# A change to a kernel

A Trainium2 kernel in raw Bass. Each change is traced through the code before it is run; then its result is given, and at the end why.

## The inputs

From the reference program:

~~~python
D_MODEL = 1024
BATCH = 1
SEQ = 1024
DEPTH = 1
MLSTM_HEADS = 4
MLSTM_HEAD_DIM = 256
MLSTM_WIDTH = MLSTM_HEADS * MLSTM_HEAD_DIM
MLSTM_CHUNK = 64
CONV_WIDTH = 4
ATTN_GROUPS = ((128, 1), (512, 4), (2048, 16))
N_GROUPS = len(ATTN_GROUPS)
HEADS_PER_GROUP = 4
ATTN_HEAD_DIM = 128
ATTN_HEADS = N_GROUPS * HEADS_PER_GROUP
ATTN_QKV_WIDTH = ATTN_HEADS * ATTN_HEAD_DIM
ATTN_OUT_WIDTH = HEADS_PER_GROUP * ATTN_HEAD_DIM
ROPE_DIM = ATTN_HEAD_DIM // 4
ROPE_THETA = 500000.0
EPS = 1e-6
IN_SPLITS = (MLSTM_WIDTH, MLSTM_WIDTH, MLSTM_WIDTH, MLSTM_WIDTH, MLSTM_HEADS, MLSTM_HEADS,
             ATTN_QKV_WIDTH, ATTN_QKV_WIDTH, ATTN_QKV_WIDTH, ATTN_OUT_WIDTH, D_MODEL, D_MODEL)
IN_WIDTH = sum(IN_SPLITS)
kernel_name = 'hybrid_mlstm_dilated_attn_block'
_drawn_inputs = setup_inputs
def setup_inputs(seed: int = 0) -> dict:
    key = jax.random.key(seed)
    ks = jax.random.split(key, 20)
    f32 = jnp.float32
    def nrm(k, shape, s):
        return jax.random.normal(k, shape, f32) * s
    x = nrm(ks[0], (BATCH, SEQ, D_MODEL), 1.0)
    c = nrm(ks[1], (BATCH, D_MODEL), 1.0)
    positions = (jax.random.randint(ks[2], (BATCH, 1), 0, 1024) + jnp.arange(SEQ)[None, :]).astype(jnp.int32)
    w_ada = nrm(ks[3], (DEPTH, D_MODEL, 3 * D_MODEL), D_MODEL ** -0.5)
    b_ada = nrm(ks[4], (DEPTH, 3 * D_MODEL), 0.02)
    g_norm = 1.0 + nrm(ks[5], (DEPTH, D_MODEL), 0.02)
    w_in = nrm(ks[6], (DEPTH, D_MODEL, IN_WIDTH), D_MODEL ** -0.5)
    b_igate = nrm(ks[7], (DEPTH, MLSTM_HEADS), 0.1)
    b_fgate = 3.0 + 3.0 * jax.random.uniform(ks[8], (DEPTH, MLSTM_HEADS), f32)
    w_conv = nrm(ks[9], (DEPTH, CONV_WIDTH, MLSTM_WIDTH), CONV_WIDTH ** -0.5)
    b_conv = nrm(ks[10], (DEPTH, MLSTM_WIDTH), 0.02)
    w_q_mlstm = nrm(ks[11], (DEPTH, MLSTM_HEADS, MLSTM_HEAD_DIM, MLSTM_HEAD_DIM), MLSTM_HEAD_DIM ** -0.5)
    w_k_mlstm = nrm(ks[12], (DEPTH, MLSTM_HEADS, MLSTM_HEAD_DIM, MLSTM_HEAD_DIM), MLSTM_HEAD_DIM ** -0.5)
    g_mlstm_head = 1.0 + nrm(ks[13], (DEPTH, MLSTM_HEADS, MLSTM_HEAD_DIM), 0.02)
    skip_mlstm = 1.0 + nrm(ks[14], (DEPTH, MLSTM_WIDTH), 0.02)
    w_out_mlstm = nrm(ks[15], (DEPTH, MLSTM_WIDTH, D_MODEL), MLSTM_WIDTH ** -0.5)
    w_out_attn = nrm(ks[16], (DEPTH, ATTN_OUT_WIDTH, D_MODEL), ATTN_OUT_WIDTH ** -0.5)
    w_out = nrm(ks[17], (DEPTH, D_MODEL, D_MODEL), D_MODEL ** -0.5)
    g_final = 1.0 + nrm(ks[18], (D_MODEL,), 0.02)
    return {'x': x, 'c': c, 'positions': positions, 'w_ada': w_ada, 'b_ada': b_ada,
            'g_norm': g_norm, 'w_in': w_in, 'b_igate': b_igate, 'b_fgate': b_fgate,
            'w_conv': w_conv, 'b_conv': b_conv, 'w_q_mlstm': w_q_mlstm, 'w_k_mlstm': w_k_mlstm,
            'g_mlstm_head': g_mlstm_head, 'skip_mlstm': skip_mlstm, 'w_out_mlstm': w_out_mlstm,
            'w_out_attn': w_out_attn, 'w_out': w_out, 'g_final': g_final}
def setup_inputs(seed=0):
    import zlib
    import numpy as np
    out = dict(_drawn_inputs(seed))
    spreads = {}
    factors = {'g_norm': 3.55,
     'b_igate': 64.0,
     'b_conv': 5.349,
     'g_mlstm_head': 64.0,
     'skip_mlstm': 24.437,
     'g_final': 8.685}
    for name, (base, spread) in spreads.items():
        noise = np.random.default_rng([zlib.crc32(name.encode()), seed]).standard_normal(out[name].shape)
        drawn = base * np.exp(spread * noise) if base else spread * noise
        out[name] = __import__('jax').numpy.asarray(drawn.astype(out[name].dtype))
    for name, factor in factors.items():
        out[name] = (out[name] * factor).astype(out[name].dtype)
    return out
~~~

## The kernel

This version passes the check below. Parts that the changes do not touch are left out, as marked.

~~~python
from contextlib import ExitStack
import numpy as np
import concourse.bass as bass
from concourse import mybir
F32, F32R, I32 = mybir.dt.float32, mybir.dt.float32r, mybir.dt.int32
ACT, ALU, AX = mybir.ActivationFunctionType, mybir.AluOpType, mybir.AxisListType
P = 128
D = 1024
S = 1024
KT = D // P
HALF = 512
HEADS, DH = 4, 256
NCH = S // P
GROUPS = 3
DIL = (1, 4, 16)
ROPE, THETA = 32, 500000.0
EPS = 1e-6
NEG = -1e30
SCALE = 128.0 ** -0.5
KSCALE = DH ** -0.5
MAIN = 18
XA, VA, OA, QKV, ZA, ZB = 0, 2, 4, 6, 15, 17
TOKEN_BANKS = {VA: (2, 3, 4, 5), OA: (0, 1, 6, 7)}
AHEAD = 4
NADA = 5
PI = float(np.pi)
class Steps:
    def __init__(self, eng, sem, turn=0, per_turn=0):
        self.eng, self.sem, self.base, self.per, self.n = eng, sem, turn * per_turn, per_turn, 0
    def __call__(self, ins):
        self.n += 1
        ins.then_inc(self.sem, 1)
        self.eng.wait_ge(self.sem, self.base + self.n)
    def end(self):
        assert not self.per or self.n == self.per, self.n
def order(ap, g, lo=0, n=S):
    return ap[:, lo:lo + n].rearrange("p (u r) -> p r u", r=DIL[g])
def stored(ap, g, lo=0, n=S):
    d = DIL[g]
    return ap.rearrange("p (r u) -> p r u", r=d)[:, :, lo // d:(lo + n) // d]
def build(nc, a, out):
    with ExitStack() as top:
        def sem(name):
            return top.enter_context(nc.semaphore(name))
        def sb(name, shape, dt=F32, ctx=top):
            return ctx.enter_context(nc.sbuf_tensor(name, shape, dt))
        def dram(name, shape):
            return nc.dram_tensor(name, shape, F32, kind="Internal").ap()
        ps = top.enter_context(nc.psum_tensor("banks", [P, 8, HALF], F32))
# ... lines 50 to 59 left out
        zero = sb("zero", [P, 1])
# ... lines 61 to 84 left out
        w_in, um_out = [[sem(f"{n}{b}") for b in range(2)] for n in ("w_in", "um_out")]
        kept = [sem("kept0"), sem("kept1")]
        tile_in = [sem(f"tile_in{k}") for k in range(KT + HEADS)]
        w_split, pool_s, proj = sem("w_split"), sem("pool_split"), sem("proj")
# ... lines 89 to 92 left out
        def first_weights(sp, chunks):
            for q in chunks:
                if q >= 2:
                    sp.wait_ge(w_split, q + 1)
                sp.dma_start(ring["wraw"][:, q % 2, :], a["w_all"][q]).then_inc(w_in[q % 2], 16)
# ... lines 98 to 100 left out
        def _(sp):
            for stage in stages:
                stage["sync"](sp)
        @block.gpsimd
        def _(pool):
            for stage in stages:
                stage["gpsimd"](pool)
        @block.tensor
        def _(pe):
            for stage in stages:
                stage["tensor"](pe)
        @block.scalar
        def _(act):
            for stage in stages:
                stage["scalar"](act)
        @block.vector
        def _(dve):
            for stage in stages:
                stage["vector"](dve)
def buffers(sb, ctx, table):
    return {name: sb(name, shape, dt, ctx) for name, shape, dt in table}
RING = [("wraw", [P, 2, D], F32), ("whi", [P, 2, D], F32R), ("wlo", [P, 2, D], F32R)]
SETTING = [
# ... lines 124 to 131 left out
STREAM = [
# ... lines 133 to 135 left out
MIXING = [
# ... lines 137 to 150 left out
FINISHING = [
# ... lines 152 to 156 left out
def setup(nc, a, sem, ps, T):
    ident, zero, band, diag = T["ident"], T["zero"], T["band"], T["diag"]
# ... lines 159 to 168 left out
        (sem(n) for n in ("c_sig", "c_silu", "x_sq", "x_var", "x_ln", "x_norm", "x_turned"))
    x_kept = sem("x_kept")
    ms_ready, h_full, g_ready = (sem(n) for n in ("ms_ready", "h_full", "g_ready"))
    DVE_HIGH, DVE_LOW = (5, 7), (5, 6, 7)
    h_high = [sem("h_high_act"), sem("h_high_dve")]
    h_low = [sem("h_low_pool"), sem("h_low_dve")]
    def high_done(eng, k):
        on = k in DVE_HIGH
        eng.wait_ge(h_high[on], sum((j in DVE_HIGH) == on for j in range(k + 1)))
    def low_done(eng, k):
        on = k in DVE_LOW
        eng.wait_ge(h_low[on], sum((j in DVE_LOW) == on for j in range(k + 1)))
    dve_s, act_s, pool_s = sem("dve_setup"), sem("act_setup"), sem("pool_setup")
# ... lines 182 to 184 left out
        def load_ada(j):
            if j >= NADA:
                sp.wait_ge(ada_used, j - NADA + 1)
            src = a["w_ada_cols"][j] if j < 2 * KT else a["w_ada_gate"][(j - 2 * KT) * P:(j - 2 * KT + 1) * P, :]
            sp.dma_start(wada[:, j % NADA, :], src).then_inc(ada_in[j % NADA], 16)
# ... lines 190 to 209 left out
    def gpsimd(pool):
        nc.gpsimd.memset(zero[:], 0.0).then_inc(pool_s, 1)
        nc.gpsimd.memset(ident[:], 0.0).then_inc(pool_s, 1)
        nc.gpsimd.memset(band[:], 0.0).then_inc(pool_s, 1)
        nc.gpsimd.memset(diag[:], 0.0).then_inc(pool_s, 1)
        nc.gpsimd.memset(halfpi[:], PI / 2).then_inc(pool_s, 1)
        nc.gpsimd.memset(starts[:], 1.0).then_inc(pool_s, 1)
        nc.gpsimd.memset(mprev[:], 0.0).then_inc(pool_s, 1)
        pool.wait_ge(pool_s, 7)
        nc.gpsimd.affine_select(out=ident[:], in_=ident[:], compare_op=ALU.not_equal, fill=1.0, base=0,
                                pattern=[[-1, P]], channel_multiplier=1).then_inc(consts, 1)
        nc.gpsimd.affine_select(out=band[:, 0:P], in_=band[:, 0:P], compare_op=ALU.is_ge, fill=NEG, base=0,
                                pattern=[[1, P]], channel_multiplier=-1).then_inc(consts, 1)
        nc.gpsimd.affine_select(out=band[:, P:], in_=band[:, P:], compare_op=ALU.is_ge, fill=NEG, base=0,
                                pattern=[[-1, P]], channel_multiplier=1).then_inc(consts, 1)
        nc.gpsimd.affine_select(out=diag[:], in_=diag[:], compare_op=ALU.is_ge, fill=NEG, base=0,
                                pattern=[[-1, P]], channel_multiplier=1).then_inc(consts, 1)
        nc.gpsimd.memset(starts[:, 0::P], 0.0).then_inc(consts, 1)
        pool.wait_ge(consts, 5)
        nc.gpsimd.memset(diag[64:128, 0:64], NEG).then_inc(consts, 1)
        pool.wait_ge(consts, 6)
        pool.wait_ge(gw_in, 16)
        nc.gpsimd.tensor_tensor(gw_hi[:], gw_raw[:], zero[:].unsqueeze(2).broadcast_to([P, KT, P]), ALU.add).then_inc(gw_split, 1)
        pool.wait_ge(gw_split, 1)
        nc.gpsimd.tensor_tensor(gw_lo[:], gw_raw[:], gw_hi[:].bitcast(F32), ALU.subtract).then_inc(gw_split, 1)
        for k in [k for k in range(KT) if k not in DVE_LOW]:
            high_done(pool, k)
            nc.gpsimd.tensor_tensor(h_lo[:, k, :], xnT[:, k, :], h_hi[:, k, :].bitcast(F32), ALU.subtract).then_inc(h_low[0], 1)
    def scalar(act):
        for b in range(2):
            act.sem_inc(T["kept"][b], 1)
        A = nc.scalar.activation
# ... lines 242 to 265 left out
        for t in range(NCH):
            act.wait_ge(x_turned, t + 1)
            for h in range(2):
                A(xnT[:, 4 * h:4 * h + 4, t * P:(t + 1) * P], ps[:, 4 + 2 * (t % 2) + h, :].rearrange("p (k c) -> p k c", k=4),
                  ACT.Copy).then_inc(x_kept, 1)
        act.wait_ge(x_kept, 2 * NCH)
        for k in range(KT):
            act.wait_ge(ms_ready, k + 1)
            A(xnT[:, k, :], xnT[:, k, :], ACT.Identity, scale=ms[:, 0, k:k + 1], bias=ms[:, 1, k:k + 1]).then_inc(h_full, 1)
            if k not in DVE_HIGH:
                act.wait_ge(h_full, k + 1)
                A(h_hi[:, k, :], xnT[:, k, :], ACT.Copy).then_inc(h_high[0], 1)
        act.wait_ge(g_ready, 2)
        low_done(act, max(k for k in range(KT) if k not in DVE_LOW))
# ... lines 280 to 284 left out
    def vector(dve):
# ... lines 286 to 293 left out
        def modulation(k):
            for j in (2, 1):
                n = 2 * k + 2 - j
                dve.wait_ge(ada_in[n % NADA], 16 * (n // NADA + 1))
                if n:
                    dve.wait_ge(ada_used, n)
                v.tensor_tensor_reduce(crow[:, 2, :], wada[:, n % NADA, :], crow[:, 1, :], 1.0,
                                       bc[:, (j - 1) * KT + k:(j - 1) * KT + k + 1], ALU.mult, ALU.add, ms[:, j, k:k + 1])\
                    .then_inc(ada_used, 1)
            dve.wait_ge(ada_used, 2 * k + 2)
            v.scalar_tensor_tensor(ms[:, 0, k:k + 1], ms[:, 2, k:k + 1], 1.0, gn[:, k:k + 1], ALU.add, ALU.mult).then_inc(ms_ready, 1)
        def high(k):
            dve.wait_ge(h_full, k + 1)
            v.tensor_copy(h_hi[:, k, :], xnT[:, k, :]).then_inc(h_high[1], 1)
        def low(k):
            high_done(dve, k)
            v.tensor_tensor(h_lo[:, k, :], xnT[:, k, :], h_hi[:, k, :].bitcast(F32), ALU.subtract).then_inc(h_low[1], 1)
        dve.wait_ge(pos_in, 16)
        ang, kk, tmp = (angle[:, j, :] for j in range(3))
# ... lines 313 to 365 left out
        v.tensor_scalar(row(2), row(2), -1.0, None, ALU.mult).then_inc(rows_ready, 1)
        v.tensor_tensor(row(0), row(0), row(5), ALU.subtract).then_inc(rows_ready, 1)
        dve.wait_ge(rows_ready, 3)
        v.tensor_tensor(by_chunk(3), by_chunk(0), by_chunk(4)[:, :, P - 1:P].broadcast_to([HEADS, NCH, P]), ALU.add)\
# ... lines 370 to 374 left out
        pe.sem_inc(T["proj"], 4)
# ... lines 376 to 392 left out
    return {"sync": sync, "gpsimd": gpsimd, "tensor": tensor, "scalar": scalar, "vector": vector}
def three_pass(t_, out, w_hi, w_lo, x_hi, x_lo, first, last):
    t_.matmul(out, w_hi, x_hi, start=first, stop=False)
    t_.matmul(out, w_hi, x_lo, start=False, stop=False)
    return t_.matmul(out, w_lo, x_hi, start=False, stop=last)
def mix(nc, a, sem, ps, T):
    ident, zero, band, diag, h_hi, h_lo = (T[n] for n in ("ident", "zero", "band", "diag", "h_hi", "h_lo"))
    rows_d, r1_d, wi_d, stat_d, coef_d, um_d, ua_d = (T[n] for n in ("rows_d", "r1_d", "wi_d", "stat_d", "coef_d", "um_d", "ua_d"))
    w_in, um_out, kept, w_split, pool_s, proj = (T[n] for n in ("w_in", "um_out", "kept", "w_split", "pool_s", "proj"))
    out_used, masked, p_kept, pv_kept, ua_done, ua_out = (T[n] for n in ("out_used", "masked", "p_kept", "pv_kept", "ua_done", "ua_out"))
    wraw, whi, wlo, qa, num1 = (T["kept_on"][n] for n in ("wraw", "whi", "wlo", "qa", "num1"))
    v1, og, hp, hc, gr, turn, cv, sg, xc, wqk, ew, dec, wqk_lo, qm, num2, fold, sw, kw, cst, hin, hnb, small, vr, vt, sm, pT, nm, st, ct, cw, \
        hpa, cosT, sinT = T["mixing"].values()
    DVE_STEPS = 68
    xc_hi, xc_lo, wqk_hi = T["xc_hi"], T["xc_lo"], T["wqk_hi"]
    M0, M1, M2, A0, A1, A2 = (ps[:, b, :] for b in range(2, 8))
    og_flat = og[:].rearrange("p c e -> p (c e)")
    szb = og_flat[:, 0:S]
    num = [cv[:], num1[:], num2[:]]
    cb = [qm[:, 0, :], qm[:, 1, :], vt[:].rearrange("p c q -> p (c q)")]
    tn = [turn[:, b, 3:3 + S] for b in range(2)]
    summed, o_sig = sem("summed"), sem("o_sig")
    fold_out, fold_split = sem("fold_out"), sem("fold_split")
    xc_high_done, xc_split, wqk_split = sem("xc_high_done"), sem("xc_split"), sem("wqk_split")
    hp_in, ready, gr_in, hc_turned, hc_done = (T["hp_in"], *(sem(n) for n in ("mix_ready", "gr_in", "hc_turned", "hc_done")))
    conv_done, conv_sig, xc_done, e_in, dec_in, wqk_in = (sem(n) for n in ("conv_done", "conv_sig", "xc_done", "e_in", "dec_in", "wqk_in"))
    e_arg, e_exp, qk_out, qk_kept = (sem(n) for n in ("e_arg", "e_exp", "qk_out", "qk_kept"))
    sk_out, sw_done, num_out, inter_kept, num_kept, gated = (sem(n) for n in ("sk_out", "sw_done", "num_out", "inter_kept", "num_kept", "gated"))
    squares, upd_out, state_done, var_done, ln_done, normed = (sem(n) for n in ("squares", "upd_out", "state_done", "var_done", "ln_done", "normed"))
    out_turned, z_sig, um_done, dve_s, act_s = (sem(n) for n in ("out_turned", "z_sig", "um_done", "dve_mix", "act_mix"))
    roped, v_turned, v_kept, score_out, max_done = (sem(n) for n in ("roped", "v_turned", "v_kept", "score_out", "max_done"))
    exp_done, p_turned, pv_out = (sem(n) for n in ("exp_done", "p_turned", "pv_out"))
    stat_out = [sem(f"stat_out{g}") for g in range(GROUPS)]
    ct_in, ct_arg, ct_exp, cw_done, coef_out = (sem(n) for n in ("ct_in", "ct_arg", "ct_exp", "cw_done", "coef_out"))
    cb_in = [sem(f"cb_in{g}") for g in range(GROUPS)]
    def stat_dest(g):
        if g == 0:
            return [(st[:, 0], stat_d[0].rearrange("(c p) w -> p c w", p=P))]
        if g == 1:
            x = stat_d[1].rearrange("(b p r) w -> r p b w", p=P, r=4)
            return [(st[:, 1, 2 * r:2 * r + 2, :], x[r]) for r in range(4)]
        x = stat_d[2].rearrange("(u c h) w -> h u c w", c=NCH, h=2)
        return [(st[64 * h:64 * h + 64, 2], x[h]) for h in range(2)]
    STATS = (1, 4, 2)
    def sync(sp):
        ahead = a["w_all"][AHEAD:AHEAD + HEADS * MAIN].rearrange("(i n) p c -> i n p c", n=MAIN)
        def weigh_groups(i):
            for g in range(GROUPS):
                sp.wait_ge(stat_out[g], i * (16 * STATS[g]) + 16 * STATS[g])
            sp.dma_start(ct[:].rearrange("p g c w -> p g (c w)"), stat_d.rearrange("g (p c) w -> p g (c w)", c=NCH)).then_inc(ct_in, 16)
            sp.wait_ge(cw_done, i + 1)
            sp.dma_start(coef_d.rearrange("g (p c) -> p g c", c=NCH), cw[:, 2]).then_inc(coef_out, 16)
            sp.wait_ge(coef_out, i * 16 + 16)
            for g in range(GROUPS):
                if g == 2:
                    sp.wait_ge(pv_kept, i * 12 + 13)
                sp.dma_start(cb[g], coef_d[g:g + 1, :].broadcast_to([P, S])).then_inc(cb_in[g], 16)
        for b in range(2):
            sp.sem_inc(um_out[b], 16)
        sp.sem_inc(ua_out, 16)
        with sp.Fori(0, HEADS) as i:
            sp.wait_ge(normed, i + 1)
            sp.dma_start(wqk[:], a["w_qk"][bass.ds(i, 1)].rearrange("o p j k e -> (o p) j k e")).then_inc(wqk_in, 16)
            sp.dma_start(gr[:], rows_d[bass.ds(i, 1)].rearrange("o q (c p) -> (o q c) p", p=P)).then_inc(gr_in, 16)
            sp.dma_start(ew[:].rearrange("p c t -> p (c t)"), r1_d[bass.ds(i, 1), :].broadcast_to([P, S])).then_inc(e_in, 16)
            sp.dma_start(dec[:], wi_d[bass.ds(i, 1), :].broadcast_to([P, NCH])).then_inc(dec_in, 16)
            for n in range(MAIN):
                if n == 16:
                    weigh_groups(i)
                b = (n + AHEAD) % 2
                sp.wait_ge(w_split, i * MAIN + (n + AHEAD + 1))
                sp.dma_start(wraw[:, b, :], ahead[bass.ds(i, 1), n].rearrange("o p c -> (o p) c")).then_inc(w_in[b], 16)
                if n in (11, 14, 15):
                    g = (11, 14, 15).index(n)
                    sp.wait_ge(exp_done, i * 24 + 8 * g + 8)
                    for src, dst in stat_dest(g):
                        sp.dma_start(dst, src).then_inc(stat_out[g], 16)
            for q in range(2):
                sp.wait_ge(um_done, i * 2 + q + 1)
                sp.dma_start(um_d[bass.ds(i, 1), q].rearrange("o p s -> (o p) s"), xc[:, q, :]).then_inc(um_out[q], 16)
            sp.wait_ge(ua_done, i + 2)
            sp.dma_start(ua_d[bass.ds(i, 1)].rearrange("o p s -> (o p) s"), szb).then_inc(ua_out, 16)
    def gpsimd(pool):
        pool.sem_inc(w_split, 2)
        with pool.Fori(0, HEADS) as i:
            for n in range(MAIN):
                raw, hi, lo = wraw[:, n % 2, :], whi[:, n % 2, :], wlo[:, n % 2, :]
                pool.wait_ge(proj, i * 2 * MAIN + 2 * n + 2)
                pool.wait_ge(w_in[n % 2], (i * (MAIN // 2) + n // 2 + 1) * 16)
                nc.gpsimd.tensor_tensor(hi, raw, zero[:].broadcast_to([P, D]), ALU.add).then_inc(pool_s, 1)
                pool.wait_ge(pool_s, i * MAIN + n + 1)
                nc.gpsimd.tensor_tensor(lo, raw, hi.bitcast(F32), ALU.subtract).then_inc(w_split, 1)
                if n == 3:
                    pool.wait_ge(wqk_in, (i + 1) * 16)
                    pool.wait_ge(ua_done, i + 1)
                    flat = lambda w: w[:].rearrange("p j k e -> p (j k e)")
                    nc.gpsimd.tensor_tensor(flat(wqk_hi), flat(wqk), zero[:].broadcast_to([P, D]), ALU.add).then_inc(wqk_split, 1)
                    pool.wait_ge(wqk_split, i * 2 + 1)
                    nc.gpsimd.tensor_tensor(flat(wqk_lo), flat(wqk), flat(wqk_hi).bitcast(F32), ALU.subtract).then_inc(wqk_split, 1)
    def blocks(g, tile):
        return 2 if (g == 0 and tile > 0) or (g == 1 and tile % 2 == 1) else 1
    def tensor(pe):
        t_ = nc.tensor
        with pe.Fori(0, HEADS) as i:
            def project(n, h):
                pe.wait_ge(w_split, i * MAIN + n + 3)
                pe.wait_ge(kept[h], i * MAIN + n + 1)
                for k in range(KT):
                    mm = three_pass(t_, ps[:, h, :], whi[:, n % 2, k * P:(k + 1) * P], wlo[:, n % 2, k * P:(k + 1) * P],
                                    h_hi[:, k, h * HALF:(h + 1) * HALF], h_lo[:, k, h * HALF:(h + 1) * HALF],
                                    k == 0, k == KT - 1)
                mm.then_inc(proj, 1)
            def chunk_kept(n):
                for h in range(2):
                    pe.wait_ge(kept[h], i * MAIN + n + 2)
            def project_tokens(n, h):
                pe.wait_ge(w_split, i * MAIN + n + 3)
                if n == VA and h == 0:
                    pe.wait_ge(out_used, i * 4 + 4)
                    pe.wait_ge(masked, i * 24 + 1)
                if n == OA and h == 0:
                    pe.wait_ge(kept[0], i * MAIN + XA + 3)
                    pe.wait_ge(kept[1], i * MAIN + XA + 3)
                if n == OA and h == 1:
                    pe.wait_ge(p_kept, i * 12 + 1)
# ... lines 518 to 520 left out
                if n in (VA + 1, OA + 1):
                    pe.wait_ge(kept[h], i * MAIN + n + 1)
                for c in range(4 * h, 4 * h + 4):
                    to = ps[:, TOKEN_BANKS[n // 2 * 2][c // 2], (c % 2) * DH:(c % 2 + 1) * DH]
                    for j in range(KT // 2):
                        k = n % 2 * (KT // 2) + j
                        w = slice(j * DH, (j + 1) * DH)
                        mm = three_pass(t_, to, h_hi[:, k, c * P:(c + 1) * P], h_lo[:, k, c * P:(c + 1) * P],
                                        whi[:, n % 2, w], wlo[:, n % 2, w], j == 0, j == KT // 2 - 1)
                mm.then_inc(proj, 1)
            def fold_weights():
                pe.wait_ge(wqk_split, i * 2 + 2)
                pe.wait_ge(p_kept, i * 12 + 1)
                pe.wait_ge(pv_kept, i * 12 + 1)
                for a_ in range(2):
                    for e in range(2):
                        cols = slice(a_ * P, (a_ + 1) * P)
                        mm = three_pass(t_, A1[:, a_ * DH:(a_ + 1) * DH], wqk_hi[:, 0, e, cols], wqk_lo[:, 0, e, cols],
                                        wqk_hi[:, 1, e, :], wqk_lo[:, 1, e, :], e == 0, e == 1)
                mm.then_inc(fold_out, 1)
            def head_q():
                pe.wait_ge(fold_split, i * 2 + 2)
                pe.wait_ge(xc_split, i * 2 + 2)
                pe.wait_ge(kept[0], i * MAIN + VA + 3)
                pe.wait_ge(out_used, i * 4 + 4)
                for j in range(4):
# ... lines 547 to 553 left out
            def scores_and_keys(c):
                pe.wait_ge(qk_kept, i * 4 + 6)
                if c:
                    pe.wait_ge(sw_done, i * 16 + 2 * c)
                cs = slice(c * P, (c + 1) * P)
                for d in range(2):
                    t_.matmul(M0[:, 0:P], xc[:, d, cs], qm[:, d, cs], start=(d == 0), stop=(d == 1))
                for d in range(2):
                    mm = t_.transpose(M0[:, P + d * P:P + (d + 1) * P], xc[:, d, cs], ident[:])
                mm.then_inc(sk_out, 1)
            def numerator(c):
                if c == 0:
                    pe.wait_ge(summed, i * 4 + 2)
                pe.wait_ge(sw_done, i * 16 + 2 * c + 2)
                if c:
                    pe.wait_ge(state_done, i * 14 + 2 * c)
                t_.matmul(M1[:, 0:DH + 1], sw[:, c % 2, :], v1[:, c, 0:DH + 1], start=True, stop=True)
                for d in range(2):
                    mm = t_.matmul(M2[:, 0:DH + 1], qm[:, d, c * P:(c + 1) * P], cst[:, d, :], start=(d == 0), stop=(d == 1))
                mm.then_inc(num_out, 1)
            def state_update(c):
                pe.wait_ge(num_kept, i * 8 + c + 2)
                for d in range(2):
                    mm = t_.matmul((M1, M2)[d][:, 0:DH + 1], kw[:, c % 2, d * P:(d + 1) * P], v1[:, c, 0:DH + 1],
                                   start=True, stop=True)
                mm.then_inc(upd_out, 1)
            def turn_output():
                pe.wait_ge(normed, i + 2)
                for j in range(4):
                    if j == 3:
                        pe.wait_ge(out_used, i * 4 + 5)
                    for c in range(4):
                        mm = t_.transpose((M0, M1, M2, M0)[j][:, c * P:(c + 1) * P],
                                          og[:, 4 * (j % 2) + c, (j // 2) * P:(j // 2 + 1) * P], ident[:])
                    mm.then_inc(out_turned, 1)
            def turn_values(g):
                chunk_kept(8 + 3 * g)
                pe.wait_ge(p_kept, i * 12 + 4 * g + 1)
                pe.wait_ge(pv_kept, i * 12 + 4 * g + 1)
                for j in range(2):
                    for c in range(4):
                        k = 4 * j + c
                        mm = t_.transpose((A1, A2)[j][:, c * P:(c + 1) * P], tn[g % 2][:, k * P:(k + 1) * P], ident[:])
                    mm.then_inc(v_turned, 1)
# ... lines 598 to 653 left out
    def scalar(act):
        A = nc.scalar.activation
        act.sem_inc(qk_kept, 2)
        act.sem_inc(pv_kept, 1)
        with act.Fori(0, HEADS) as i:
            def keep(n, h):
                act.wait_ge(proj, i * 2 * MAIN + 2 * n + h + 5)
                src, fn = ps[:, h, :], ACT.Copy
                tok = slice(h * HALF, (h + 1) * HALF)
                if n < 2:
                    if n == 1 and h == 0:
                        act.wait_ge(ua_done, i + 1)
                    dst = tn[n][:, tok]
                elif n < QKV:
                    if n == VA and h == 0:
                        act.wait_ge(T["rows_ready"], 3)
                    if n == OA and h == 0:
                        act.wait_ge(ua_out, (i + 1) * 16)
                    if n == OA + 1:
                        act.wait_ge(summed, i * 4 + h + 1)
                    b = TOKEN_BANKS[n // 2 * 2][2 * h]
                    src = ps[:, b:b + 2, :].rearrange("p b (c e) -> p (b c) e", e=DH)
                    dst = tn[h].rearrange("p (c e) -> p c e", e=DH) if n % 2 else (v1, og)[n // OA][:, 4 * h:4 * h + 4, 0:DH]
                elif n < ZA:
                    g, j = (n - QKV) // 3, (n - QKV) % 3
                    dst = stored(tn[g % 2] if j == 2 else qa[:, g % 2, j, :], g, h * HALF, HALF)
                    src = src.rearrange("p (u r) -> p r u", r=DIL[g])
                elif n < ZB:
                    if n == ZA and h == 0:
                        act.wait_ge(roped, i * 6 + 6)
                    if n == ZA + 1 and h == 0:
                        act.wait_ge(um_done, i * 2 + 1)
                    dst = sg[:, tok]
                else:
                    if h == 0:
                        act.wait_ge(out_used, i * 4 + 8)
                    dst = szb[:, tok]
                A(dst, src, fn).then_inc(kept[h], 1)
            def o_sigmoid(h):
                act.wait_ge(summed, i * 4 + h + 3)
                part = og[:, 4 * h:4 * h + 4, :]
                A(part, part, ACT.Sigmoid).then_inc(o_sig, 1)
            def z_sigmoid(n):
                act.wait_ge(kept[0], i * MAIN + n + 2)
                act.wait_ge(kept[1], i * MAIN + n + 2)
                if n > ZA:
                    act.wait_ge(um_done, i * 2 + n - ZA)
                A(tn[1], szb if n == ZB else sg[:], ACT.Sigmoid).then_inc(z_sig, 1)
            def conv_sigmoid(q):
                act.wait_ge(conv_done, i * 2 + q + 1)
                if q:
                    act.wait_ge(xc_done, i * 2 + 1)
                A(sg[:], cv[:], ACT.Sigmoid).then_inc(conv_sig, 1)
            def xc_high(q):
                act.wait_ge(xc_done, i * 2 + q + 1)
                A(xc_hi[:, q, :], xc[:, q, :], ACT.Copy).then_inc(xc_high_done, 1)
            def fold_high():
                act.wait_ge(fold_out, i + 1)
                A(fold[:, 0].rearrange("p d e -> p (d e)"), A1, ACT.Copy, scale=KSCALE).then_inc(fold_split, 1)
            def head_keep():
                for j in range(4):
                    e, h = j // 2, j % 2
                    act.wait_ge(qk_out, i * 4 + j + 1)
                    A(qm[:, e, h * HALF:(h + 1) * HALF], (M0, M1)[h], ACT.Copy).then_inc(qk_kept, 1)
            def intra_weights():
                act.wait_ge(e_arg, i + 1)
                act.wait_ge(hc_turned, i + 1)
                A(hc[:, 0, :], A2[:, 0:NCH], ACT.Copy).then_inc(hc_done, 1)
                A(hc[:, 1:4, :], A2[:, NCH:4 * NCH].rearrange("p (q c) -> p q c", q=3), ACT.Exp).then_inc(hc_done, 1)
                act.wait_ge(dec_in, (i + 1) * 16)
                A(dec[:], dec[:], ACT.Exp).then_inc(hc_done, 1)
                act.wait_ge(hc_done, i * 3 + 3)
                for c in range(NCH):
                    ins = A(ew[:, c, :], ew[:, c, :], ACT.Exp, bias=hc[:, 0, c:c + 1])
                ins.then_inc(e_exp, 1)
            def inter(c):
                act.wait_ge(num_out, i * 8 + c + 1)
                act.wait_ge(num_kept, i * 8 + c + 1)
                if c:
                    act.wait_ge(squares, i * 8 + c)
                A(hin[:], M2[:, 0:DH + 1], ACT.Copy, scale=hc[:, 1, c:c + 1]).then_inc(inter_kept, 1)
                act.wait_ge(gated, i * 8 + c + 1)
                A(hin[:, 0:DH], og[:, c, :], ACT.Square, accum_out=vr[:, 0, c:c + 1]).then_inc(squares, 1)
            def rstd():
                act.wait_ge(var_done, i + 1)
                A(vr[:, 2, :], vr[:, 1, :], ACT.Ln).then_inc(act_s, 1)
                act.wait_ge(act_s, i + 1)
                A(vr[:, 3, :], vr[:, 2, :], ACT.Exp, scale=-0.5).then_inc(ln_done, 1)
            def attend(g, x):
                if x >= 2:
                    s = x - 2
                    act.wait_ge(pv_out, i * 12 + 4 * g + s + 1)
                    A(num[g][:, 2 * P * s:2 * P * (s + 1)], A2[:, 0:2 * P], ACT.Copy).then_inc(pv_kept, 1)
                if x < 4:
                    act.wait_ge(max_done, i * 12 + 4 * g + x + 1)
                    for u in range(2):
                        b = blocks(g, 2 * x + u)
                        A(sm[:, x % 2, u, 0:b * P], sm[:, x % 2, u, 0:b * P], ACT.Exp, bias=nm[:, x % 2, u:u + 1],
                          accum_out=st[:, g, 2 * x + u, 1:2]).then_inc(exp_done, 1)
            for n in range(MAIN):
                c, g = n - 7, (n - 9) // 3
                keep(n, 0)
                if n == 2:
                    conv_sigmoid(0)
                if n == 3:
                    xc_high(1)
                    fold_high()
                    intra_weights()
                if n == 5:
                    head_keep()
                if 0 <= c < NCH:
                    inter(c)
                if n >= 9:
                    attend(g, 2 * (n - 9 - 3 * g))
                if n == ZB:
                    act.wait_ge(ct_arg, i + 1)
                    A(cw[:, 1], cw[:, 1], ACT.Exp).then_inc(ct_exp, 1)
                if n == QKV:
                    o_sigmoid(0)
                keep(n, 1)
                if n == QKV:
                    o_sigmoid(1)
                if n == 2:
                    conv_sigmoid(1)
                    xc_high(0)
                if n == 14:
                    rstd()
                if n >= ZA:
                    z_sigmoid(n)
                if n >= 9:
                    attend(g, 2 * (n - 9 - 3 * g) + 1)
    def vector(dve):
        v = nc.vector
        ones = v.memset(v1[:, :, DH:DH + 2], 1.0)
        ones.then_inc(ready, 1)
        v.memset(turn[:, :, 0:3], 0.0).then_inc(ready, 1)
        for s, k in ((num_kept, 1), (normed, 1), (p_kept, 1)):
            dve.sem_inc(s, k)
        dve.wait_ge(hp_in, 16)
        dve.wait_ge(ready, 2)
        with dve.Fori(0, HEADS) as i:
            step = Steps(dve, dve_s, i, DVE_STEPS)
            def chunk_kept(n):
                for h in range(2):
                    dve.wait_ge(kept[h], i * MAIN + n + 2)
            def conv(q):
                chunk_kept(q)
# ... lines 801 to 811 left out
            def conv_gate(q):
                dve.wait_ge(conv_sig, i * 2 + q + 1)
                dve.wait_ge(um_out[q], (i + 1) * 16)
                v.tensor_tensor(xc[:, q, :], cv[:], sg[:], ALU.mult).then_inc(xc_done, 1)
            def xc_low(q):
                dve.wait_ge(xc_high_done, i * 2 + q + 1)
                v.tensor_tensor(xc_lo[:, q, :], xc[:, q, :], xc_hi[:, q, :].bitcast(F32), ALU.subtract).then_inc(xc_split, 1)
            def fold_low():
                dve.wait_ge(fold_split, i * 2 + 1)
                v.scalar_tensor_tensor(fold[:, 1].rearrange("p d e -> p (d e)"), A1, KSCALE,
                                       fold[:, 0].rearrange("p d e -> p (d e)").bitcast(F32), ALU.mult, ALU.subtract).then_inc(fold_split, 1)
            def intra_args():
                dve.wait_ge(e_in, (i + 1) * 16)
                v.tensor_tensor(ew[:], ew[:], band[:, 0:P].unsqueeze(1).broadcast_to([P, NCH, P]), ALU.add).then_inc(e_arg, 1)
            def add_half(n, h):
                dve.wait_ge(kept[h], i * MAIN + n + 2)
                part = (v1, og)[n // OA][:, 4 * h:4 * h + 4, 0:DH]
                v.tensor_tensor(part, part, tn[h].rearrange("p (c e) -> p c e", e=DH), ALU.add).then_inc(summed, 1)
            def rope(n):
                g, j = (n - QKV) // 3, (n - QKV) % 3
# ... lines 832 to 842 left out
            def weigh(c):
                dve.wait_ge(sk_out, i * 8 + c + 1)
                if c == 0:
                    dve.wait_ge(e_exp, i + 1)
                v.tensor_tensor(sw[:, c % 2, :], M0[:, 0:P], ew[:, c, :], ALU.mult).then_inc(sw_done, 1)
                v.tensor_scalar(kw[:, c % 2, :], M0[:, P:P + DH], hc[:, 3, c:c + 1], None, ALU.mult).then_inc(sw_done, 1)
            def head_out(c):
                if c == 0:
                    dve.wait_ge(o_sig, i * 2 + 2)
                dve.wait_ge(inter_kept, i * 8 + c + 1)
                if c:
# ... lines 854 to 862 left out
            def state(c):
                dve.wait_ge(upd_out, i * 7 + c + 1)
                for d in range(2):
                    v.scalar_tensor_tensor(cst[:, d, :], cst[:, d, :], dec[:, c:c + 1], (M1, M2)[d][:, 0:DH + 1],
                                           ALU.mult, ALU.add).then_inc(state_done, 1)
            def head_norm():
                dve.wait_ge(squares, i * 8 + 8)
                v.tensor_scalar(vr[:, 1, :], vr[:, 0, :], 1.0 / DH, EPS, ALU.mult, ALU.add).then_inc(var_done, 1)
                for q in range(2):
                    v.tensor_scalar(xc[:, q, :], xc[:, q, :], hp[:, q, 5:6], None, ALU.mult)
                dve.wait_ge(ln_done, i + 1)
                step(v.tensor_tensor(vr[:, 4, :], vr[:, 3, :], vr[:, 3, :], ALU.mult))
                step(v.tensor_tensor(vr[:, 4, :], vr[:, 4, :], vr[:, 1, :], ALU.mult))
                step(v.tensor_scalar(vr[:, 4, :], vr[:, 4, :], -0.5, 1.5, ALU.mult, ALU.add))
                step(v.tensor_tensor(vr[:, 5, :], vr[:, 4, :], vr[:, 3, :], ALU.mult))
                v.tensor_tensor(og[:], og[:], vr[:, 5, :].unsqueeze(2).broadcast_to([P, NCH, DH]), ALU.mult).then_inc(normed, 1)
            def head_scaled():
                for j in range(4):
                    q, h = j // 2, j % 2
                    dve.wait_ge(out_turned, i * 4 + j + 1)
                    part = xc[:, q, h * HALF:(h + 1) * HALF]
                    v.scalar_tensor_tensor(part, (M0, M1, M2, M0)[j], hp[:, q, 6:7], part, ALU.mult, ALU.add).then_inc(out_used, 1)
            def silu_za(q):
                dve.wait_ge(z_sig, i * 3 + q + 1)
                step(v.tensor_tensor(sg[:], sg[:], tn[1], ALU.mult))
                if q == 0:
                    dve.wait_ge(out_used, i * 4 + 8)
                v.tensor_tensor(xc[:, q, :], xc[:, q, :], sg[:], ALU.mult).then_inc(um_done, 1)
# ... lines 891 to 915 left out
            def weigh_groups():
# ... lines 917 to 920 left out
                step(v.tensor_tensor(top, top, mx[:, 2, :], ALU.max))
                v.tensor_tensor(ex, mx, top.unsqueeze(1).broadcast_to([P, GROUPS, NCH]), ALU.subtract).then_inc(ct_arg, 1)
                dve.wait_ge(ct_exp, i + 1)
                step(v.tensor_tensor(pr, ex, dn, ALU.mult))
                step(v.tensor_tensor(cw[:, 3, 1, :], pr[:, 0, :], pr[:, 1, :], ALU.add))
                step(v.tensor_tensor(cw[:, 3, 1, :], cw[:, 3, 1, :], pr[:, 2, :], ALU.add))
                step(v.reciprocal(cw[:, 3, 2, :], cw[:, 3, 1, :]))
                v.tensor_tensor(wt, ex, cw[:, 3, 2, :].unsqueeze(1).broadcast_to([P, GROUPS, NCH]), ALU.mult).then_inc(cw_done, 1)
            def scale_group(g):
                if g == 2:
                    dve.wait_ge(pv_kept, i * 12 + 13)
                dve.wait_ge(cb_in[g], (i + 1) * 16)
                step(v.tensor_tensor(stored(num[g], g), stored(num[g], g), order(cb[g], g), ALU.mult))
            def merge_groups():
                for g in (0, 1):
                    scale_group(g)
                step(v.tensor_tensor(order(num[0], 1), order(num[0], 1), stored(num[1], 1), ALU.add))
                scale_group(2)
                step(v.tensor_tensor(order(num[0], 2), order(num[0], 2), stored(num[2], 2), ALU.add))
                dve.wait_ge(z_sig, i * 3 + 3)
                step(v.tensor_tensor(szb, szb, tn[1], ALU.mult))
                v.tensor_tensor(szb, szb, num[0], ALU.mult).then_inc(ua_done, 1)
# ... lines 943 to 984 left out
def gates_at(m):
    return 2 * m if m < 2 else 4 * m - 2
def branches_at(m):
    return 4 + 4 * m if m < KT - 1 else 4 * KT - 2
def merge(nc, a, sem, ps, T):
    h_hi, h_lo, um_d, ua_d, mg_d, zero = (T[n] for n in ("h_hi", "h_lo", "um_d", "ua_d", "mg_d", "zero"))
    w_in, um_out, kept, tile_in, w_split, pool_s, proj = (T[n] for n in ("w_in", "um_out", "kept", "tile_in", "w_split", "pool_s", "proj"))
# ... lines 992 to 994 left out
    raw, whi, wlo, qa, mg = (T["kept_on"][n] for n in ("wraw", "whi", "wlo", "qa", "num1"))
    b_raw, b_hi, b_lo, raw_lo = (T[n] for n in ("b_raw", "b_hi", "b_lo", "raw_lo"))
    KA = HEADS
    KB = KT + KA
    Q0 = HEADS * MAIN
    SPLIT0, PROJ0 = 2 + Q0, 4 + 2 * Q0
    GATES_DONE = PROJ0 + 2 * (gates_at(KT - 1) + 2)
    dve_s, sig_done = sem("dve_merge"), T["sig_done"]
    width = lambda l: KA * P if l >= 4 and l % 2 == 1 and (l >= 28 or l % 4 == 1) else D
    def sync(sp):
        ahead = a["w_all"][Q0 + 5:Q0 + 29].rearrange("(t j) p c -> t j p c", j=8)
        def load(l):
            sp.wait_ge(w_split, Q0 + l + 1)
            sp.dma_start(raw[:, l % 2, 0:width(l)], a["w_all"][Q0 + l, :, 0:width(l)]).then_inc(w_in[l % 2], 16)
        sp.wait_ge(um_out[0], 16 * HEADS + 16)
        sp.wait_ge(um_out[1], 16 * HEADS + 16)
        sp.wait_ge(ua_out, 16 * HEADS + 16)
        for k in range(KT):
            sp.dma_start(b_raw[:, k, :], um_d[k // 2, k % 2]).then_inc(tile_in[k], 16)
        load(4)
        for k in range(KT, KB):
            sp.dma_start(b_raw[:, k, :], ua_d[k - KT]).then_inc(tile_in[k], 16)
        with sp.Fori(0, KT // 2 - 1) as t:
            for l in range(5, 13):
                sp.wait_ge(w_split, t * 8 + (Q0 + l + 1))
                sp.dma_start(raw[:, l % 2, 0:width(l)], ahead[bass.ds(t, 1), l - 5, :, 0:width(l)].rearrange("o p c -> (o p) c"))\
                  .then_inc(w_in[l % 2], 16)
        load(29)
        load(30)
        sp.wait_ge(proj, GATES_DONE)
        for k in range(KT):
            sp.dma_start(raw_lo[:, k, :], a["w_out"][k * P:(k + 1) * P, :]).then_inc(tile_in[k], 16)
        load(31)
    def gpsimd(pool):
        def split(l, at):
            n = width(l)
            pool.wait_ge(proj, 2 * at + (PROJ0 - 2))
            pool.wait_ge(w_in[l % 2], 8 * at + (8 * (Q0 - l % 2) + 16))
            nc.gpsimd.tensor_tensor(whi[:, l % 2, 0:n], raw[:, l % 2, 0:n], zero[:].broadcast_to([P, n]), ALU.add).then_inc(pool_s, 1)
            pool.wait_ge(pool_s, at + (Q0 + 1))
            nc.gpsimd.tensor_tensor(wlo[:, l % 2, 0:n], raw[:, l % 2, 0:n], whi[:, l % 2, 0:n].bitcast(F32), ALU.subtract)\
              .then_inc(w_split, 1)
        for l in range(4):
            split(l, l)
        with pool.Fori(0, KT // 2 - 1) as t:
            for j in range(8):
                split(4 + j, t * 8 + (4 + j))
        for l in range(28, 32):
            split(l, l)
    def tensor(pe):
        def product(l, at, j, bank_free, k0, kn, x_hi, x_lo, x_done=None):
            pe.wait_ge(w_split, at + (SPLIT0 + 1))
            for h in range(2):
                bank_free(h)
                for k in range(kn):
                    if x_done is not None and h == 0:
                        pe.wait_ge(x_done, k0 + k + 1)
                    mm = three_pass(nc.tensor, ps[:, 2 * j + h, :], whi[:, l % 2, k * P:(k + 1) * P], wlo[:, l % 2, k * P:(k + 1) * P],
                                    x_hi[:, k0 + k, h * HALF:(h + 1) * HALF], x_lo[:, k0 + k, h * HALF:(h + 1) * HALF],
                                    k == 0, k == kn - 1)
                mm.then_inc(proj, 1)
        def gates(l, at, m):
            for j in range(2):
                def sigmoid_read(h):
                    if isinstance(m, int) and m == 0:
                        if j == 0:
                            pe.wait_ge(kept[h], HEADS * MAIN + 1)
                        else:
                            pe.wait_ge(out_used, 4 * HEADS + 4)
                    else:
                        pe.wait_ge(sig_done, 4 * m + (2 * j + h - 3))
                product(l + j, at + j, j, sigmoid_read, 0, KT, h_hi, h_lo)
        def branches(l, at, m):
            def merged(h):
                pe.wait_ge(merged_half, 4 * m + (2 * h + 1))
            product(l, at, 2, merged, 0, KT, b_hi, b_lo, b_lo_done)
            product(l + 1, at + 1, 3, merged, KT, KA, b_hi, b_lo, b_lo_done)
# ... lines 1072 to 1083 left out
    def scalar(act):
        A = nc.scalar.activation
        def sigmoids(m, b, j, at):
            for h in range(2):
                act.wait_ge(proj, 2 * at + (PROJ0 + h + 1))
                A(qa[:, b, j, h * HALF:(h + 1) * HALF], ps[:, 2 * j + h, :], ACT.Sigmoid).then_inc(sig_done, 1)
        def split_high(ks):
            for k in ks:
                act.wait_ge(tile_in[k], 32 if k < KT else 16)
                A(b_hi[:, k, :], b_raw[:, k, :], ACT.Copy).then_inc(b_hi_done, 1)
        act.sem_inc(mg_out, 16)
        for j, ks in enumerate((range(0, 3), range(3, 6), range(6, 9), range(9, 12))):
# ... lines 1096 to 1103 left out
        for k in range(KT):
# ... lines 1105 to 1107 left out
            act.wait_ge(tile_in[k], 48)
            A(h_hi[:, k, :], raw_lo[:, k, :], ACT.Copy).then_inc(w_hi_done, 1)
        act.wait_ge(merged_half, 4 * KT + 4)
        act.dma_start(mg_d[KT - 1], mg[:]).then_inc(mg_out, 16)
    def vector(dve):
        v = nc.vector
        def merge_tile(m, b, at):
            for h in range(2):
                tok = slice(h * HALF, (h + 1) * HALF)
                sa, sc = qa[:, b, 0, tok], qa[:, b, 1, tok]
                dve.wait_ge(sig_done, 4 * m + 4)
                dve.wait_ge(proj, 2 * at + (PROJ0 + h + 1))
                if h == 0:
                    dve.wait_ge(mg_out, 16 * m + 16)
# ... lines 1122 to 1126 left out
        def w_out_low(ks):
            for k in ks:
                dve.wait_ge(w_hi_done, k + 1)
                v.tensor_tensor(h_lo[:, k, :], raw_lo[:, k, :], h_hi[:, k, :].bitcast(F32), ALU.subtract).then_inc(w_lo_done, 1)
        dve.sem_inc(merged_half, 4)
        dve.sem_inc(T["added"], 4)
        for k in range(KB):
            dve.wait_ge(b_hi_done, k + 1)
            v.tensor_tensor(b_lo[:, k, :], b_raw[:, k, :], b_hi[:, k, :].bitcast(F32), ALU.subtract).then_inc(b_lo_done, 1)
        with dve.Fori(0, KT // 2 - 1) as t:
            for b in range(2):
# ... lines 1138 to 1143 left out
def finish(nc, a, out, sem, ps, T):
    mg_d, acc_d, w_hi, w_lo, zero = (T[n] for n in ("mg_d", "acc_d", "h_hi", "h_lo", "zero"))
    w_lo_done, mg_out, merged_half, proj, sig_done = (T[n] for n in ("w_lo_done", "mg_out", "merged_half", "proj", "sig_done"))
# ... lines 1147 to 1156 left out
    PER = 12
    BRANCH_DONE = 4 + 2 * (HEADS * MAIN + branches_at(KT - 1) + 1)
    def sync(sp):
        for b in range(2):
            sp.sem_inc(y_out[b], 16)
        sp.wait_ge(proj, BRANCH_DONE)
        sp.dma_start(gate[:], acc_d).then_inc(gate_in, 16)
        sp.dma_start(bg[:], a["b_gate"].broadcast_to([P, D])).then_inc(row_in, 16)
        sp.dma_start(gf[:], a["g_final"].broadcast_to([P, D])).then_inc(row_in, 16)
        with sp.Fori(0, NCH // 2) as t:
            for b in range(2):
# ... lines 1168 to 1171 left out
    def gpsimd(pool):
        rows = mg_d.rearrange("k p s -> p k s")
        def split(b, ks, m_raw, done):
            nc.gpsimd.tensor_tensor(m_hi[:, b, ks], m_raw, zero[:].unsqueeze(2).broadcast_to([P, ks.stop - ks.start, P]), ALU.add)\
              .then_inc(m_hi_done, 1)
            pool.wait_ge(m_hi_done, done)
            return nc.gpsimd.tensor_tensor(m_lo[:, b, ks], m_raw, m_hi[:, b, ks].bitcast(F32), ALU.subtract)
        pool.wait_ge(mg_out, 16 * KT)
        for b in range(2):
            pool.dma_start(mr[:, b, 0:KT - 1], rows[:, 0:KT - 1, b * P:(b + 1) * P]).then_inc(m_in[b], 16)
        pool.wait_ge(proj, BRANCH_DONE)
        nc.gpsimd.memset(ones[:], 1.0).then_inc(ones_set, 1)
        pool.wait_ge(m_in[0], 16)
        split(0, slice(0, KT - 1), mr[:, 0, 0:KT - 1], 1).then_inc(m_part, 1)
        pool.wait_ge(merged_half, 4 * KT + 2)
        split(0, slice(KT - 1, KT), mg[:, 0:P].unsqueeze(1), 2).then_inc(m_split, 1)
        pool.wait_ge(m_in[1], 16)
        split(1, slice(0, KT - 1), mr[:, 1, 0:KT - 1], 3).then_inc(m_part, 1)
        split(1, slice(KT - 1, KT), mg[:, P:2 * P].unsqueeze(1), 4).then_inc(m_split, 1)
        pool.wait_ge(mg_out, 16 * KT + 16)
        pool.wait_ge(m_part, 2)
        with pool.Fori(1, NCH // 2) as t:
            for b in range(2):
                pool.wait_ge(m_split, t * 2 + (b - 1))
                pool.dma_start(mr[:, b], rows[:, :, bass.ds((t * 2 + b) * P, P)]).then_inc(m_in[b], 16)
                pool.wait_ge(prod, t * 4 + (2 * b - 2))
                pool.wait_ge(m_in[b], t * 16 + 16)
                split(b, slice(0, KT), mr[:, b], t * 2 + (b + 3)).then_inc(m_split, 1)
# ... lines 1200 to 1220 left out
    def scalar(act):
        A = nc.scalar.activation
# ... lines 1223 to 1267 left out
def kernel(**inputs):
# ... lines 1269 to 1271 left out
    w_in = x["w_in"][0]
    def tiles(w):
        return np.ascontiguousarray(w.reshape(-1, P, w.shape[1]).transpose(1, 0, 2)).reshape(P, -1)
# ... lines 1275 to 1313 left out
    rope = np.stack([np.tile(freq, 2), np.repeat([-1.0, 1.0], half)], 1).astype(np.float32)
# ... lines 1315 to 1325 left out
    for k, v in arrays.items():
        feed["in_" + k] = np.ascontiguousarray(v)
        aps[k] = nc.dram_tensor("in_" + k, v.shape, mybir.dt.from_np(v.dtype), kind="ExternalInput").ap()
    out = nc.dram_tensor("out_rows", (S, D), F32, kind="ExternalOutput").ap()
# ... lines 1330 to 1333 left out
~~~

## The check

Each version is built for the chip and then run in the instruction-level simulator with its race detector on. The run must end, and the outputs must be finite and agree with the reference within bounds. A version can fail by a data race, a semaphore race, a deadlock, NaN or inf, wrong values, a read of memory that it has not written, or a refusal by the build. The simulator fills memory that was never written with NaN and refuses most reads of bytes that still belong to an earlier tile.

## Change 1, to the kernel above

~~~diff
--- before.py
+++ after.py
@@ -474,15 +474,18 @@
             sp.dma_start(ua_d[bass.ds(i, 1)].rearrange("o p s -> (o p) s"), szb).then_inc(ua_out, 16)
     def gpsimd(pool):
         pool.sem_inc(w_split, 2)
+        for n in range(2):
+            pool.wait_ge(w_in[n], 16)
+            nc.gpsimd.tensor_tensor(whi[:, n, :], wraw[:, n, :], zero[:].broadcast_to([P, D]), ALU.add).then_inc(pool_s, 1)
+            pool.wait_ge(pool_s, n + 1)
+            nc.gpsimd.tensor_tensor(wlo[:, n, :], wraw[:, n, :], whi[:, n, :].bitcast(F32), ALU.subtract).then_inc(w_split, 1)
         with pool.Fori(0, HEADS) as i:
             for n in range(MAIN):
                 raw, hi, lo = wraw[:, n % 2, :], whi[:, n % 2, :], wlo[:, n % 2, :]
-                pool.wait_ge(proj, i * 2 * MAIN + 2 * n + 2)
-                pool.wait_ge(w_in[n % 2], (i * (MAIN // 2) + n // 2 + 1) * 16)
-                nc.gpsimd.tensor_tensor(hi, raw, zero[:].broadcast_to([P, D]), ALU.add).then_inc(pool_s, 1)
-                pool.wait_ge(pool_s, i * MAIN + n + 1)
+                pool.wait_ge(proj, i * 2 * MAIN + 2 * n + 6)
+                pool.wait_ge(pool_s, i * MAIN + n + 3)
                 nc.gpsimd.tensor_tensor(lo, raw, hi.bitcast(F32), ALU.subtract).then_inc(w_split, 1)
-                if n == 3:
+                if n == 1:
                     pool.wait_ge(wqk_in, (i + 1) * 16)
                     pool.wait_ge(ua_done, i + 1)
                     flat = lambda w: w[:].rearrange("p j k e -> p (j k e)")
@@ -689,6 +692,10 @@
                         act.wait_ge(out_used, i * 4 + 8)
                     dst = szb[:, tok]
                 A(dst, src, fn).then_inc(kept[h], 1)
+            def weights_high(n):
+                act.wait_ge(proj, i * 2 * MAIN + 2 * n + 6)
+                act.wait_ge(w_in[n % 2], (i * (MAIN // 2) + n // 2 + 2) * 16)
+                A(whi[:, n % 2, :], wraw[:, n % 2, :], ACT.Copy).then_inc(pool_s, 1)
             def o_sigmoid(h):
                 act.wait_ge(summed, i * 4 + h + 3)
                 part = og[:, 4 * h:4 * h + 4, :]
@@ -771,6 +778,7 @@
                 if n == QKV:
                     o_sigmoid(0)
                 keep(n, 1)
+                weights_high(n)
                 if n == QKV:
                     o_sigmoid(1)
                 if n == 2:
@@ -1034,7 +1042,7 @@
             pool.wait_ge(pool_s, at + (Q0 + 1))
             nc.gpsimd.tensor_tensor(wlo[:, l % 2, 0:n], raw[:, l % 2, 0:n], whi[:, l % 2, 0:n].bitcast(F32), ALU.subtract)\
               .then_inc(w_split, 1)
-        for l in range(4):
+        for l in range(2, 4):
             split(l, l)
         with pool.Fori(0, KT // 2 - 1) as t:
             for j in range(8):
~~~

### Trace

1. Hunks in order.
 - Hunk 1, `mix.gpsimd`: a prologue splits chunks 0 and 1 into `whi`/`wlo`. Loop trip n loses the `hi` add and its `w_in` wait, waits `proj` 2n+6 and `pool_s` n+3, and writes only `lo`. The `wqk` split moves from n == 3 to n == 1.
 - Hunk 2, `mix.scalar`: new `weights_high(n)` waits `proj` and `w_in`, writes `whi[:, n % 2]` and increments `pool_s`.
 - Hunk 3 calls it after `keep(n, 1)`.
 - Hunk 4, `merge.gpsimd`: the first splits run over l = 2, 3 instead of 0..3.

2. Which chunk does pool trip n now split? `proj` starts at 4 and gains 2 per chunk, so 2n+6 means chunk n is finished. Its buffer n % 2 is then free, and the new content is chunk n+2. `w_split` is 2, then 4 after the prologue, then n+5 after trip n. `project` of chunk n+2 waits (n+2)+3 = n+5, which agrees. The last trip, i = 3 and n = 17, waits `proj` 108+34+6 = 148 = 4+2·72 (chunks 0..71) and leaves `w_split` at 76 (chunks 0..73).

3. `w_in` in `weights_high`: for i = 0, n = 0 the wait is 32, the second load on buffer 0, chunk 2. For i = 1, n = 5 it is (9+2+2)·16 = 208, the 13th odd load, chunk 25 = 18+5+2. For i = 3, n = 17 it is (27+8+2)·16 = 592, the 37th odd load, chunk 73. All are the intended loads. The loader reuses a `wraw` slot for chunk n+4 only at `w_split` n+5, after the `lo` of chunk n+2, and that trip waited for the ACT instruction through `pool_s`.

4. Merge hand-over: chunks 72 and 73 are l = 0, 1, with `width(l)` = D, so full rows are right. For l = 2 the waits are `proj` 4+146 = 150 (chunk 72 finished), `w_in[0]` 16+576+16 = 608 = 38·16 (chunk 74), and `pool_s` 2+73 = 75. Before it `pool_s` is 2+72 = 74, so its own add makes 75. `load(4)` waits `w_split` 77, reached after l = 2. The counts join.

5. Operands: `A(whi[...], wraw[...], ACT.Copy)` reads SBUF F32 and writes SBUF F32R, the form `xc_high` already has, and ScalarE may write SBUF. `whi` is overwritten after chunk n's matmuls (`proj` 2n+6). Those waited for that chunk's `lo`, so the earlier reader of `whi` is also finished. The prologue drops waits on `proj` 2 and 4, both covered by the initial `pe.sem_inc(T["proj"], 4)`. No matmul has read `whi` by then.

6. Can ACT block? `keep(n, 1)` already waits `proj` 2n+6, so only the `w_in` wait is new. Chunk n+2 is loaded at sync trip n-2. Sync trip 12 needs the eight exps of group 0, given on ACT by n = 10, while the load is needed at n = 14. Trip 15 needs group 1, given by n = 13 and needed at n = 17. Trip 16 passes `weigh_groups`, which needs `ct_exp` and all of `pv_kept` from ACT n = 17. Its load serves the next head's `weights_high(0)`. Sync's end-of-head waits, `um_done` and `ua_done`, also rest on the ACT work of the same head. No cycle appears.

7. Can PE block? Ordinary chunk n+2 waits `kept` for chunk n+1, already later on ACT than `weights_high(n)`. Chunk 4 is a token chunk and now needs `weights_high(2)`. ACT precedes that with `conv_sigmoid(0)`, which needs only DVE's `conv(0)` on chunk 0. Chunk 3 needs `keep(1, 1)`, behind `ua_done` of the previous head. The call orders of PE and DVE are left out, so nothing more is claimed there.

8. `wqk` at n == 1: it still follows the split of chunk 3 and stands behind `proj` 2+6 = 8, the same value as at old n = 3. `wqk_in` and `ua_done` are unchanged. The next overwrite of `wqk` comes a head later, behind later `w_split` waits. This place is sound.

9. Whose increments does each `pool_s` wait count? Formerly only Pool incremented it; now ACT does too. Inside the loop only ACT increments it. Pool trip n wants 2+n+1, which needs both prologue increments plus ACT's first n+1. In merge, Pool's increments come after it has waited for 74. That leaves the prologue.

10. Prologue, n = 0: `hi` of chunk 0, wait 1, `lo`, `w_split` = 3. ACT's first increment needs `proj` 6, hence `w_split` 3, so this wait is met by Pool's own add alone.

11. Prologue, n = 1: Pool waits `w_in[1]` 16, issues `hi` of chunk 1 with `pool_s` +1, then waits `pool_s` 2. Is ACT's increment from `weights_high(0)` held back until that wait has passed? Its conditions are `proj` ≥ 6 and `w_in[0]` ≥ 32. `proj` 6 means both halves of chunk 0. The `keep` formula 2n+h+5 fixes those as the first two products, and they ask only for `w_split` 3. `w_in[0]` 32 is chunk 2's load, which in `first_weights` asks for `w_split` ≥ 3. Neither needs `w_split` 4 or the chunk 1 add. `keep(0, h)` adds nothing about chunk 1.

12. So after `w_split` = 3 two paths run unordered: Pool's `hi` of chunk 1, and PE chunk 0 → ACT `weights_high(0)` → `pool_s` +1. If chunk 1's load or its add is late, `pool_s` reaches 2 by chunk 0's `hi` plus ACT's increment. The wait then passes without chunk 1's `hi` being complete, and `lo` may read `whi[:, 1]` too soon. On likely timing Pool wins, since chunk 0 is 48 large matmuls, but timing is not an order. `weights_high(1)` cannot do this: it needs `proj` 8, which needs `w_split` 4, after the `lo` of chunk 1.

13. Weighing: counts, widths, buffer reuse and the traced wait chains hold, so wrong values or a hang are unlikely. The fault met first is the wait `pool.wait_ge(pool_s, n + 1)` at n = 1, which Pool's increment or ACT's unordered one can meet. A data race on `whi[:, 1]` would only follow from it. The forecast is a report of a semaphore race on `pool_s` early in the first head; the remaining chance is a detector that accepts the benign timing.

Verdict before the run: it fails with a semaphore race (chance of passing: 22 in 100).

### Result

The version failed with a semaphore race.

~~~text
SemaphoreRace: Activation (I-3946) increments semaphore 119:pool_split from 2 to 3 and is not ordered after Pool (I-563)'s wait for it >= 2, which can be met by Pool (I-561) (incremented it to 2) and also by this update: on hardware the wait may pass after either.
~~~

## Trying a fix

Steps 11 and 12 found this: Pool's I-563 is the prologue's wait for `pool_split` >= 2, I-561 the chunk 1 add, and Activation's I-3946 the unordered increment from `weights_high(0)`. A repair must pass that wait before raising `w_split` to 3, which releases chunk 0's matmuls.

~~~diff
--- before.py
+++ after.py
@@ -478,5 +478,6 @@
             pool.wait_ge(w_in[n], 16)
             nc.gpsimd.tensor_tensor(whi[:, n, :], wraw[:, n, :], zero[:].broadcast_to([P, D]), ALU.add).then_inc(pool_s, 1)
-            pool.wait_ge(pool_s, n + 1)
+        pool.wait_ge(pool_s, 2)
+        for n in range(2):
             nc.gpsimd.tensor_tensor(wlo[:, n, :], wraw[:, n, :], whi[:, n, :].bitcast(F32), ALU.subtract).then_inc(w_split, 1)
         with pool.Fori(0, HEADS) as i:
~~~

Both `hi` adds now precede one wait for 2, and both `lo` subtractions follow it. ACT's first `pool_s` increment needs `proj` 6, hence `w_split` 3, hence that wait. Later ACT increments follow the ones each loop wait counted. Chunk 1's load waits for no split, so waiting for it before chunk 0's `lo` cannot block. Totals stay 2 and 4. The remaining risk is a hang in left-out PE or DVE orders. Chance of passing: 88 in 100.

The patched version passed the check.

The run confirms that both adds before one wait of 2 end the report; it passed without a hang, and the patched version was not run on a chip. It cures the fault. Given up: chunk 0's `lo` and its matmuls now wait for chunk 1's load and add. "A repair must pass that wait before" is too strong: holding ACT's first increment until `w_split` 4 would also order it.

## Why change 1 failed

For a wait for at least a count, an uncounted increment is safe if ordered after the wait or after the increments that the wait counted. Before the change only Pool incremented `pool_s`, waiting after each add. With change 1 the wait could pass early on a chip. Yet `hi` and `lo` cover the same partitions, and the Trainium skill's GPSIMD page puts the stale reads on partitions that a different core wrote in the preceding Pool instruction, so damage is not settled (not run).

The trace in hindsight. Step 11 decided it: it showed that `weights_high(0)` needs only `w_split` 3, and step 12 drew the second way to reach 2. Steps 7 and 11 lean on PE and DVE call orders that are left out; step 7 says so, step 11 infers chunk 0's place from `keep`. Step 12's `lo` reading too soon remains open for a chip. The patched version, which keeps the same loads, `proj` waits and moved `wqk` split, settles in the simulator the doubts about deadlock and counts in steps 2 to 8. The merge count of step 4, 74 then 75, holds there too.

To carry over. When a change lets another engine increment a semaphore, take every wait on it, prologue included, and check whether a new increment that the wait does not count can arrive before that wait has passed without following the increments it counts.
